# A change to a kernel

A Trainium2 kernel in Tile. Each change is traced through the code before it is run; then its result is given, and at the end why.

## The inputs

From the reference program:

~~~python
D_MODEL = 1024
BATCH = 1
SEQ = 512
DEPTH = 1
CONV_DIM = D_MODEL
CONV_KERNEL = 31
SSM_EXPAND = 2
SSM_DIM = SSM_EXPAND * D_MODEL
SSM_HEAD_DIM = 64
SSM_HEADS = SSM_DIM // SSM_HEAD_DIM
SSM_GROUPS = 4
SSM_STATE = 128
SSM_CONV = 4
SSM_CHUNK = 128
SSM_BC = 2 * SSM_GROUPS * SSM_STATE
FFN_DIM = 2816
FFN_CONV = 3
DN_ALPHA = (2 * DEPTH) ** 0.25
DN_BETA = (8 * DEPTH) ** -0.25
LN_EPS = 1e-5
RMS_EPS = 1e-5
IN_SIZES = (2 * CONV_DIM, SSM_DIM, SSM_DIM + SSM_BC, SSM_HEADS, D_MODEL, D_MODEL)
IN_DIM = sum(IN_SIZES)
DEPTH_2 = 2
N_META = 16
MIX_WIDTH = D_MODEL
ATTN_WIDTH = MIX_WIDTH // 2
CONV_WIDTH = MIX_WIDTH - ATTN_WIDTH
HEAD_DIM = 64
N_Q_HEADS = ATTN_WIDTH // HEAD_DIM
N_KV_HEADS = 2
GROUP = N_Q_HEADS // N_KV_HEADS
KV_WIDTH = N_KV_HEADS * HEAD_DIM
CONV_GROUPS = 8
CONV_K = 3
WINDOW = 128
BLOCK = 128
LEAD_PAD = BLOCK - N_META
ROPE_THETA = 500000.0
ROT_DIM = HEAD_DIM // 4
D_FF = 4 * D_MODEL
IN_WIDTH = ATTN_WIDTH + 2 * KV_WIDTH + 3 * CONV_WIDTH
def setup_inputs(seed=0):
    out = dict(first_inputs(seed))
    for name, value in second_inputs(seed + 1).items():
        if name != "x":
            out[name + "_2"] = value
    return out
def setup_inputs(seed=0):
    import zlib
    import numpy as np
    out = dict(_drawn_inputs(seed))
    spreads = {}
    factors = {'conv_dw_b': 4.177,
     'conv_ln_g': 3.74,
     'conv_ln_b': 7.72,
     'ssm_conv_b': 6.191,
     'ssm_d': 6.994,
     'ssm_norm_w': 3.715,
     'ffn_dw_b': 6.411,
     'sinks_2': 8.0}
    for name, (base, spread) in spreads.items():
        noise = np.random.default_rng([zlib.crc32(name.encode()), seed]).standard_normal(out[name].shape)
        drawn = base * np.exp(spread * noise) if base else spread * noise
        out[name] = __import__('jax').numpy.asarray(drawn.astype(out[name].dtype))
    for name, factor in factors.items():
        out[name] = (out[name] * factor).astype(out[name].dtype)
    return out
~~~

## The kernel

This version passes the check below. Parts that the changes do not touch are left out, as marked.

~~~python
from contextlib import ExitStack
import numpy as np
import concourse.bass as bass
import concourse.tile as tile
from concourse import mybir
from concourse._compat import with_exitstack
F32 = mybir.dt.float32
F32R = mybir.dt.float32r
BF16 = mybir.dt.bfloat16
I32 = mybir.dt.int32
AF = mybir.ActivationFunctionType
ALU = mybir.AluOpType
AX = mybir.AxisListType
PSUM = bass.MemoryType.PSUM
ALPHA = float(2.0 ** 0.25)
SHUF = list(range(8, 16)) + list(range(0, 8)) + list(range(16, 32))
VEC = [
    ("ln_in_g", 0, 8), ("ln_in_b", 0, 8), ("conv_dw_w", 0, 248), ("conv_dw_b", 0, 8),
    ("conv_ln_g", 0, 8), ("conv_ln_b", 0, 8), ("ssm_conv_w", 0, 96), ("ssm_conv_b", 0, 24),
    ("ssm_norm_w", 0, 16), ("ssm_d", 0, 16), ("ssm_dt_bias", 0, 1), ("ssm_a_log", 0, 1),
    ("ln1_g", 0, 8), ("ln1_b", 0, 8), ("ffn_dw_w", 0, 132), ("ffn_dw_b", 0, 44),
    ("ln2_g", 0, 8), ("ln2_b", 0, 8),
# ... lines 23 to 27 left out
VOFF = {}
NV = 0
# ... lines 30 to 32 left out
C_ID, C_ONE = 0, 128
C_COS, C_SIN = 256, 256 + 528
NC32 = 256 + 2 * 528
B_ID, B_SSD, B_ATT, B_SEL = 0, 128, 256, 512
# ... lines 37 to 39 left out
SEGX = [(16, 256, 128, 2), (272, 256, 128, 2)]
CH = 16
NBLK = 8 * 72 + 64 + 128 + 64 + 8 * 44 + 22 * 12 + 2 * (8 * 18 + 64 + 8 * 32 + 32 * 8 + 16 * 4)
NCHUNK = (NBLK + CH - 1) // CH
class Weights:
    def __init__(self, g, src, order):
        self.g, self.src, self.order = g, src, order
        self.raw, self.units, self.held = {}, {}, set()
        self.loaded = self.done = 0
    def hold(self, skip, n):
        u = (len(self.order) + 7) // 8 + skip
        assert u >= self.done, (u, self.done)
        self.held |= set(range(u, u + n))
    def load(self, parts):
        g, c = self.g, self.loaded
        self.loaded += 1
        r = self.raw[c] = g.wraw.tile([128, 2, 8, 128], F32, tag="raw", name="raw")
        src = self.src[c].rearrange("p (u k m) -> p u k m", u=2, k=8)
        n = 2 // parts
        for i in range(0, 2, n):
            g.dma(g.nc.sync, r[:, i:i + n], src[:, i:i + n])
            yield
    def _ahead(self, unit):
# ... lines 63 to 66 left out
        while self.done < min(2 * self.loaded, unit + (HAH if self.done in self.held else AHEAD)):
# ... lines 68 to 71 left out
            else:
                hi = g.whi.tile([128, 8, 128], F32R, tag="whi", name="whi")
                lo = g.wlo.tile([128, 8, 128], F32R, tag="wlo", name="wlo")
# ... lines 75 to 79 left out
    def take(self, desc):
        n = len(self.order)
        assert n < NBLK
        if n % 8 == 0:
            with self.g.tc.high_priority(offset=PRIO if n else P0):
                self._ahead(n // 8)
            self.units.pop(n // 8 - 1, None)
        self.order.append(desc)
        hi, lo = self.units[n // 8]
        return hi[:, n % 8], lo[:, n % 8]
# ... lines 90 to 92 left out
def block_kernel(ctx, tc, xin, meta, wst, wdt, vec, c32, c16, out, order):
# ... lines 94 to 96 left out
    pool = lambda n, b, **k: ctx.enter_context(tc.tile_pool(name=n, bufs=b, **k))
    const = pool("const", 1)
    g.wraw, g.whi, g.wlo = pool("wraw", 2), pool("whi", NW), pool("wlo", NW)
    pa, sm = pool("pa", NA), pool("sm", 6)
# ... lines 101 to 103 left out
    def A(name, dt=F32R):
        return new(pa, [128, 2, 528], dt, "A", name)
    def F(name, dt=F32):
        tag = FTAG.get(name, "Fe")
        return new(pfs[tag], [128, 528], dt, tag, name)
    turn = {"side": True, "pm": 0, "px": 0}
    def PM(name="pm"):
        turn["pm"] += 1
        z = not turn["side"] and turn["pm"] % 3 == 0
        return new(pz if z else pm, [128, 512], F32, "pz" if z else "pm", name)
    def PX(name="px"):
        turn["px"] += 1
        z = turn["side"] and turn["px"] % 2 == 0
        return new(pz if z else px, [128, 512], F32, "pz" if z else "px", name)
    def S(shape, name, dt=F32):
        return sm.tile(shape, dt, tag=name, name=name)
    DEP = mybir.DependencyInfo(mybir.DependencyClass.NoSync, mybir.DependencyReason.DATA)
    tags, taken, last_in = {}, set(), {}
    def new(pool_, shape, dt, tag, name):
        t = pool_.tile(shape, dt, tag=tag, name=name)
        tags[t.tensor.name] = tag
        return t
    def first(r, o):
        n = o.tensor.name
        if n in tags and n not in taken:
            taken.add(n)
            tag = tags[n]
            if tag in last_in:
                tc.add_manual_dep(r.ins, last_in[tag], DEP, reason="slot order")
            last_in[tag] = r.ins.name
        return r
    def tt(o, a, b, op):
        return first(nc.vector.tensor_tensor(o, a, b, op=op), o)
    def stt(o, a, c, b, op0, op1):
        return first(nc.vector.scalar_tensor_tensor(o, a, c, b, op0=op0, op1=op1), o)
    def ts(o, a, c, d, **k):
        return first(nc.vector.tensor_scalar(o, a, c, d, **k), o)
    def act(o, a, f, **k):
        return first(nc.scalar.activation(o, a, f, **k), o)
    def acopy(o, a):
        return first(nc.scalar.copy(o, a), o)
    def mmul(o, a, b, start, stop):
        r = first(nc.tensor.matmul(o, a, b, start=start, stop=stop), o)
        return r
    def transpose(o, a, i):
        return first(nc.tensor.transpose(o, a, i), o)
    def dma(q, o, a):
        return first(q.dma_start(o, a), o)
    def memset(o, v):
        return first(nc.vector.memset(o, v), o)
    g.dma = dma
    g.tt, g.act_copy, g.A = tt, acopy, A
    tasks = []
    def start(gen, every=0):
        t = [gen, every, every / 2]
        if every:
            tasks.append(t)
        else:
            finish(t)
        return t
    def finish(t):
        for _ in t[0]:
            pass
        if t in tasks:
            tasks.remove(t)
    def tick():
        for t in list(tasks):
            t[2] += 1
            while t[2] >= t[1]:
                t[2] -= t[1]
                if next(t[0], tasks) is tasks:
                    tasks.remove(t)
                    break
    cc = const.tile([128, C_COS], F32, tag="cc", name="cc")
    cb16 = const.tile([128, NC16], BF16, tag="cb16", name="cb16")
    vv = const.tile([128, NV], F32, tag="vv", name="vv")
    xr = []
    with tc.high_priority(offset=100000):
# ... lines 182 to 192 left out
    ident, ones = (cc[:, o:o + 128] for o in (C_ID, C_ONE))
# ... lines 194 to 197 left out
    def V(name, i=0, l=0):
        o = VOFF[name, l] + i
        return vv[:, o:o + 1]
    mhalf = const.tile([128, 4], F32, tag="mhalf", name="mhalf")
    nc.vector.memset(mhalf, -0.5)
    def rsqrt(v, p, n):
        y = S([128, 4], "rs_y")[:p, :n]
        nc.gpsimd.tensor_tensor(y, v, mhalf[:p, :n], op=ALU.pow)
        return y
    def colsum(acc, tk, nt):
        ps = PX("pcs")
        with tc.high_priority(offset=-LATE):
            for j in range(nt):
                mmul(ps[:tk, j:j + 1], acc[:, j * tk:(j + 1) * tk], ones[:, 0:1], start=True,
                     stop=True)
        return ps[:tk, :nt]
    def meansq(acc, tk, nt, width, eps):
        ps = colsum(acc, tk, nt)
        v = S([128, 4], "msv")[:tk, :nt]
        if isinstance(eps, float):
            ts(v, ps, 1.0 / width, eps, op0=ALU.mult, op1=ALU.add)
        else:
            stt(v, ps, 1.0 / width, eps, op0=ALU.mult, op1=ALU.add)
        return v
    def rstd_bcast(acc, tk, nt, width, eps):
        v = meansq(acc, tk, nt, width, eps)
        r = rsqrt(v, tk, nt)
        ps = PX("pbc")
        with tc.high_priority(offset=-LATE2):
            for j in range(nt):
                mmul(ps[:, j * tk:(j + 1) * tk], r[:, j:j + 1].to_broadcast([tk, 128]),
                     ident[:tk, :tk], start=True, stop=True)
        return ps[:, 0:nt * tk]
    def split(dst, src):
        acopy(dst[0], src)
        tt(dst[1], src, dst[0].bitcast(F32), op=ALU.subtract)
    def gemm(acts, name, segs, mt, kt0=0):
        pss = [PM() for _ in segs]
        n = len(acts)
        for k in range(n):
            hi, lo = ws.take((name, kt0 + k, mt))
            for p, (c0, cn) in zip(pss, segs):
                mmul(p[:, :cn], hi, acts[k][:, 0, c0:c0 + cn], start=(k == 0), stop=False)
                mmul(p[:, :cn], hi, acts[k][:, 1, c0:c0 + cn], start=False, stop=False)
            for p, (c0, cn) in zip(pss, segs):
                mmul(p[:, :cn], lo, acts[k][:, 0, c0:c0 + cn], start=False, stop=(k == n - 1))
            tick()
        return [p[:, :cn] for p, (c0, cn) in zip(pss, segs)]
    def gemm_ko(acts, name, ms):
        pss = [PM() for _ in ms]
        for k, x in enumerate(acts):
            for m, p in zip(ms, pss):
                hi, lo = ws.take((name, k, m))
                mmul(p, hi, x[:, 0, 0:512], start=(k == 0), stop=False)
                mmul(p, hi, x[:, 1, 0:512], start=False, stop=False)
                mmul(p, lo, x[:, 0, 0:512], start=False, stop=(k == len(acts) - 1))
        return pss
    def gemm_ab(acts, name, ms, segs, evac, then=None, kt0=0, first=None, again=False, bank=False,
                ko=False):
        n = len(acts)
        blk, pss = {}, {}
        def part(m, si, ks):
            c0, cn = segs[si][:2]
            if bank:
                if m not in pss:
                    pss[m] = PM()
                p = pss[m][:, si * cn:(si + 1) * cn]
            else:
                if (m, si) not in pss:
                    pss[m, si] = PM()
                p = pss[m, si][:, :cn]
            for k in ks:
                if (m, k) not in blk or again:
                    blk[m, k] = ws.take((name, kt0 + k, m))
                hi, lo = blk[m, k]
                mmul(p, hi, acts[k][:, 0, c0:c0 + cn], start=(k == 0), stop=False)
                mmul(p, hi, acts[k][:, 1, c0:c0 + cn], start=False, stop=False)
                mmul(p, lo, acts[k][:, 0, c0:c0 + cn], start=False, stop=(k == n - 1))
                tick()
            if ks[-1] == n - 1:
                evac(m, si, pss[m] if bank else p)
        k0 = {}
        if first is not None:
            for m in ms[:first[0]]:
                part(m, 0, range(first[1]))
                k0[m] = first[1]
            first[2]()
        for si in range(2):
            if ko:
                for k in range(n):
                    for m in ms:
                        part(m, si, [k])
            else:
                for m in ms:
                    part(m, si, range(0 if si else k0.get(m, 0), n))
            if si == 0 and then is not None:
                then()
    class Sum:
        def __init__(self, cn, late=0):
            self.late = late
            self.t, self.cn, self.n, self.prev = F("sum")[:, :cn], cn, 0, None
        def square(self, x):
            self.flush()
            if self.n == 0:
                act(self.t, x, AF.Square)
            else:
                self.prev = F("sq")[:, :self.cn]
                act(self.prev, x, AF.Square)
            self.n += 1
        def flush(self):
            if self.prev is not None:
                with tc.high_priority(offset=-self.late):
                    tt(self.t, self.t, self.prev, op=ALU.add)
                self.prev = None
            return self.t
    ALL = [(0, 512)]
    def layer_norm(tiles, seg, cb, acc=None):
        c0, cn, tk, nt = seg
        sl = slice(c0, c0 + cn)
        if acc is None:
            acc = F("lnacc")[:, :cn]
            tt(acc, tiles[0][:, sl], tiles[1][:, sl], op=ALU.add)
            for i in range(2, 8):
                tt(acc, acc, tiles[i][:, sl], op=ALU.add)
                yield
        mu = PX("pmu")[:, :cn]
        mmul(mu, ones, acc, start=True, stop=True)
        sq = Sum(cn)
        for i in range(8):
            x = tiles[i][:, sl]
            stt(x, mu, -1.0 / 1024, x, op0=ALU.mult, op1=ALU.add)
            sq.square(x)
            yield
        sq.flush()
        r = rstd_bcast(sq.t, tk, nt, 1024, 1e-5)
        for i in range(8):
            x = tiles[i][:, sl]
# ... lines 335 to 337 left out
    def run(gen):
        for _ in gen:
            pass
# ... lines 341 to 347 left out
    for q in range(4):
        with tc.high_priority(offset=STP * (5 - q)):
            for j in range(2):
                nc.vector.bn_stats(st[:, q, j, :], xr[q][:, j * 512:(j + 1) * 512])
            nc.vector.bn_aggr(mv[:, q, :], st[:, q].rearrange("p a b -> p (a b)"))
            o = slice(q, q + 1)
            ts(lv[:, o], mv[:, q, 1:2], 1e-5, None, op0=ALU.add)
            tc.keep_in_program_order(nc.gpsimd.tensor_tensor(lr[:, o], lv[:, o], mhalf[:, 0:1], op=ALU.pow))
            if q < 3:
                nc.gpsimd.tensor_tensor(nm[:, o], mv[:, q, 0:1], lr[:, o], op=ALU.mult)
                nc.gpsimd.tensor_tensor(nm[:, o], zero4[:, o], nm[:, o], op=ALU.subtract)
                act(xr[q], xr[q], AF.Identity, scale=lr[:, o], bias=nm[:, o])
            else:
                x0, x1 = (xr[q][:, j * 512:(j + 1) * 512] for j in range(2))
# ... lines 362 to 364 left out
    for f in range(9):
        if f < 8:
            ps = PX("ptr")
            for q in range(4):
                transpose(ps[:, q * 128:(q + 1) * 128], xr[q][:, f * 128:(f + 1) * 128], ident)
            t = F("xt")[:, 0:512]
            act(t, ps, AF.Identity, scale=V("ln_in_g", f), bias=V("ln_in_b", f))
            xts.append(t)
        if f:
            h_ = hA[f - 1]
            if f % 2:
                first(nc.vector.tensor_copy(h_[:, 0, 0:512], xts[f - 1]), h_)
            else:
                acopy(h_[:, 0, 0:512], xts[f - 1])
            tt(h_[:, 1, 0:512], xts[f - 1], h_[:, 0, 0:512].bitcast(F32), op=ALU.subtract)
    for name, n in (("conv_dw_w", 248), ("conv_ln_g", 8), ("conv_ln_b", 8), ("ssm_conv_w", 96),
                    ("ssm_conv_b", 24), ("ffn_dw_w", 66), ("ffn_dw_b", 22)):
        o = VOFF[name, 0]
        ts(vv[:, o:o + n], vv[:, o:o + n], 0.5, None, op0=ALU.mult)
    vts, cts = {}, {}
    def conv31(i):
        v = vts[i]
        if i % 2 == 0:
            cts["t"] = A(f"c{i}", F32)
        c = cts[i] = cts["t"][:, i % 2, 0:512]
        act(c, v, AF.Identity, scale=V("conv_dw_w", i * 31 + 30), bias=V("conv_dw_b", i))
        with tc.high_priority(offset=-CONV):
            for j in range(29, -1, -1):
                s = 30 - j
                stt(c[:, s:], v[:, :512 - s], V("conv_dw_w", i * 31 + j), c[:, s:],
                    op0=ALU.mult, op1=ALU.add)
    def glu(i):
# ... lines 397 to 403 left out
        v = vts["t"][:, i % 2, 0:512]
        act(v, pg_, AF.Tanh, scale=0.5)
        stt(v, v, 1.0, pa_, op0=ALU.add, op1=ALU.mult)
        vts[i] = v
        conv31(i)
    DT = {}
    def time_steps():
        raw = A("wdt", F32).rearrange("p a b -> p (a b)")[:, 0:1024]
        dma(nc.scalar, raw, wdt)
        wh, wl = (A(f"wdt{j}").rearrange("p a b -> p (a b)")[:, 0:1024] for j in range(2))
        split((wh, wl), raw)
        ps = PM("pdt")
        for k in range(8):
            sl = slice(k * 128, (k + 1) * 128)
            mmul(ps, wh[:, sl], hA[k][:, 0, 0:512], start=(k == 0), stop=False)
            mmul(ps, wh[:, sl], hA[k][:, 1, 0:512], start=False, stop=False)
            mmul(ps, wl[:, sl], hA[k][:, 0, 0:512], start=False, stop=(k == 7))
        yield
        w = lambda name: F(name)[:, 0:128]
        x, e, u, s = w("dtx"), w("dte"), w("dtu"), w("dts")
        for c in range(4):
            q = slice(32 * c, 32 * c + 32)
            act(x[q], ps[q, c * 128:(c + 1) * 128], AF.Identity, bias=V("ssm_dt_bias")[q])
        stt(e, x, -1.0, x, op0=ALU.mult, op1=ALU.max)
        act(e, e, AF.Exp, scale=-1.0)
        ts(u, e, 2.0, None, op0=ALU.add)
        nc.vector.reciprocal(u, u)
        tt(s, e, u, op=ALU.mult)
        tt(e, s, s, op=ALU.mult)
        ts(u, e, 1.0 / 17, 1.0 / 15, op0=ALU.mult, op1=ALU.add)
        for n in (13, 11, 9, 7, 5, 3, 1):
            tt(u, u, e, op=ALU.mult)
            ts(u, u, 1.0 / n, None, op0=ALU.add)
        tt(u, u, s, op=ALU.mult)
        ts(x, x, 0.0, None, op0=ALU.max)
        stt(x, u, 2.0, x, op0=ALU.mult, op1=ALU.add)
        ah = S([128, 1], "ahead")
        act(ah, V("ssm_a_log"), AF.Exp)
# ... lines 442 to 445 left out
        tok = const.tile([128, 4, 4, 32], F32, tag="tok", name="tok")
        dtT, nacs, dtds, cd = (tok[:, i] for i in range(4))
        pt = PX("pdt2")
        transpose(pt[:, 0:128], x, ident)
        transpose(pt[:, 128:256], u, ident)
        pv = pt[:, 0:256].rearrange("p (i c h) -> p i c h", i=2, c=4)
        first(nc.vector.tensor_copy(dtT, pv[:, 0]), dtT)
        ts(nacs, pv[:, 1], -1.0, None, op0=ALU.mult)
        ahl = F("ahl", BF16)[:, 0:512]
        b16 = F("dtb", BF16)[:, 0:128]
# ... lines 456 to 462 left out
        yield
        pl = PX("plast")
        mmul(pl[:, 0:128], ident[:, 127:128].to_broadcast([128, 128]), nacs.rearrange("p c h -> p (c h)"), start=True, stop=True)
        plv = pl[:, 0:128].rearrange("p (c h) -> p c h", c=4)
        act(cd, plv, AF.Exp, scale=-1.0)
        tt(dtds, nacs, plv, op=ALU.subtract)
        act(dtds, dtds, AF.Exp)
        tt(dtds, dtT, dtds, op=ALU.mult)
        DT["t"] = ahl, dtT, nacs, dtds, cd
    XG, YN = {}, {}
    def xbc_tile(m, dst):
        ps, = gemm(hA, "w_in", ALL, 32 + m)
        act(dst, ps, AF.Identity, scale=V("ssm_conv_w", m * 4 + 3), bias=V("ssm_conv_b", m))
        for j in (2, 1, 0):
            s = 3 - j
            stt(dst[:, s:], ps[:, :512 - s], V("ssm_conv_w", m * 4 + j), dst[:, s:],
                op0=ALU.mult, op1=ALU.add)
        th = F("th")[:, 0:512]
        act(th, dst, AF.Tanh)
        stt(dst, th, 1.0, dst, op0=ALU.add, op1=ALU.mult)
    def ssd_in(gr):
        bc = A(f"bc{gr}", F32)
        xbc_tile(16 + gr, bc[:, 0, 0:512])
        xbc_tile(20 + gr, bc[:, 1, 0:512])
        xs = [A(f"x{gr}_{j}", F32) for j in range(2)]
        for j in range(4):
            xbc_tile(4 * gr + j, xs[j // 2][:, j % 2, 0:512])
        XG[gr] = (bc, xs)
    def ssd_core(gr):
        ahl, dtT, nacs, dtds, cd = DT["t"]
        bc, xs_ = XG[gr]
        bT, cT = bc[:, 0, 0:512], bc[:, 1, 0:512]
        pcb = PX("pcb")
        for c in range(4):
            sl = slice(c * 128, (c + 1) * 128)
            mmul(pcb[:, sl], bT[:, sl], cT[:, sl], start=True, stop=True)
        cbs = F("cbs")[:, 0:512]
        acopy(cbs, pcb)
        pbt = PX("pbt")
        for c in range(3):
            transpose(pbt[:, c * 128:(c + 1) * 128], bT[:, c * 128:(c + 1) * 128], ident)
        btok = F("btok")[:, 0:384]
        acopy(btok, pbt[:, 0:384])
        pend = []
        def flush():
            while pend:
                pend.pop(0)()
        for hf in range(2):
            X = xs_[hf]
# ... lines 512 to 516 left out
            for cp in range(2):
                pt = PX("ptx")
                for c in range(2):
                    for t in range(2):
                        cs = (2 * cp + c) * 128
                        transpose(pt[:, (2 * c + t) * 128:(2 * c + t + 1) * 128],
                                            X[:, t, cs:cs + 128], ident)
                pv = pt.rearrange("p (c h q) -> p c h q", c=2, h=4)
                bb = lambda a, n: a[:, 2 * cp:2 * cp + n, h0:h0 + 4, None].to_broadcast([128, n, 4, 64])
                tt(v4(xt[:, 2 * cp:2 * cp + 2]), pv, bb(dtT, 2), op=ALU.mult)
                n = 2 if cp == 0 else 1
                tt(v4(xd[:, 2 * cp:2 * cp + n]), pv[:, 0:n], bb(dtds, n), op=ALU.mult)
            yield
            for c in range(3):
                ps = PX("pst")[:, 0:256]
                mmul(ps, btok[:, c * 128:(c + 1) * 128], xd[:, c, :], start=True, stop=True)
                if c == 0:
                    acopy(pr[:, 0, :], ps)
                else:
                    pq = pr[:, c, :].rearrange("p (h q) -> p h q", h=4)
                    tt(pq, pr[:, c - 1, :].rearrange("p (h q) -> p h q", h=4),
                       cd[:, c, h0:h0 + 4, None].to_broadcast([128, 4, 64]), op=ALU.mult)
                    tt(pr[:, c, :], pr[:, c, :], ps, op=ALU.add)
            yield
            for t in range(2):
                h = h0 + 2 * t
                flush()
                pE = PX("pE")[:, 0:384]
                for r in range(2):
                    mmul(pE[64 * r:64 * r + 64], sel[:, h + r:h + r + 1].to_broadcast([128, 64]),
                         ahl[:, 128:512], start=True, stop=True)
                e = F("e")[:, 0:384]
                act(e, pE, AF.Exp)
                po = PX("po")[:, 0:384]
                for c in range(3):
                    mmul(po[:, c * 128:(c + 1) * 128], pr[:, c, 128 * t:128 * t + 128],
                         cT[:, (c + 1) * 128:(c + 2) * 128], start=True, stop=True)
                tt(e, e, po, op=ALU.mult)
                x_ = X[:, t, 0:512]
                d = V("ssm_d", 4 * gr + 2 * hf + t)
                stt(x_[:, 128:512], x_[:, 128:512], d, e, op0=ALU.mult, op1=ALU.add)
                act(x_[:, 0:128], x_[:, 0:128], AF.Copy, scale=d)
                decs = []
                for r in range(2):
                    pA = PX("pA")
                    mmul(pA, sel[:, h + r:h + r + 1].to_broadcast([128, 128]), ahl, start=True,
                         stop=False)
                    mmul(pA, identb, mask_ssd, start=False, stop=True)
                    dec = F("dec")[:, 0:512]
                    for c in range(4):
                        sl = slice(c * 128, (c + 1) * 128)
                        act(dec[:, sl], pA[:, sl], AF.Exp, bias=nacs[:, c, h + r:h + r + 1])
                    tt(dec, dec, cbs, op=ALU.mult)
                    decs.append(dec)
                    if r == 0:
                        yield
                def products(t=t, decs=decs, xt=xt, x_=x_):
                    py = PX("py")
                    for c in range(4):
                        sl = slice(c * 128, (c + 1) * 128)
                        for r in range(2):
                            hc = 64 * (2 * t + r)
                            mmul(py[64 * r:64 * r + 64, sl], xt[:, c, hc:hc + 64], decs[r][:, sl],
                                 start=True, stop=True)
                    tt(x_, x_, py, op=ALU.add)
                pend.append(products)
                yield
        flush()
    def ssd_gate(gr):
        _, xs_ = XG.pop(gr)
        acc = F("zacc")[:, 0:512]
        for j in range(4):
            ps, = gemm(hA, "w_in", ALL, 16 + 4 * gr + j)
            y = xs_[j // 2][:, j % 2, 0:512]
            th = F("zth")[:, 0:512]
            act(th, ps, AF.Tanh, scale=0.5)
            stt(th, th, 1.0, ps, op0=ALU.add, op1=ALU.mult)
            stt(y, th, 0.5, y, op0=ALU.mult, op1=ALU.mult)
            if j == 0:
                act(acc, y, AF.Square)
# ... lines 597 to 601 left out
    def ssd_norm(gr, acc, xs_):
        r = rstd_bcast(acc, 128, 4, 512, 1e-5)
        for j in range(4):
            y = xs_[j // 2][:, j % 2, 0:512]
            stt(y, y, V("ssm_norm_w", 4 * gr + j), r, op0=ALU.mult, op1=ALU.mult)
            yn = A(f"yn{gr}_{j}")
            split((yn[:, 0, 0:512], yn[:, 1, 0:512]), y)
            YN[4 * gr + j] = yn
            yield
    CN = {}
    def conv_norm():
        def cb(i):
            x = cts[i]
            w = F("cw")[:, 0:512]
            act(w, x, AF.Identity, scale=V("conv_ln_g", i), bias=V("conv_ln_b", i))
            act(x, x, AF.Tanh, scale=V("conv_ln_g", i), bias=V("conv_ln_b", i))
            stt(x, x, 1.0, w, op0=ALU.add, op1=ALU.mult)
            CN[i] = A(f"cn{i}")
            split((CN[i][:, 0, 0:512], CN[i][:, 1, 0:512]), x)
            del cts[i]
        yield from layer_norm([cts[i] for i in range(8)], (0, 512, 128, 4), cb)
    gate = {}
    def gate_tile(which, m):
        pg, = gemm(hA, "w_in", ALL, 56 + 8 * which + m)
        if which == 1:
            t = F("gb")[:, 0:512]
        else:
            if m % 2 == 0:
                gate["t"] = A(f"ga{m}", F32)
            t = gate["t"][:, m % 2, 0:512]
        act(t, pg, AF.Tanh, scale=0.5)
        gate[which, m] = t
    part = {}
    def ssm_out(half, m):
        ps, = gemm([YN[8 * half + k] for k in range(8)], "w_ssm_out", ALL, m, kt0=8 * half)
        if half == 0:
            if m % 2 == 0:
                part["t"] = A(f"part{m}", F32)
            part[m] = part["t"][:, m % 2, 0:512]
            acopy(part[m], ps)
        else:
            t = gate.pop((1, m))
            tt(part[m], part[m], ps, op=ALU.add)
            stt(part[m], t, 1.0, part[m], op0=ALU.add, op1=ALU.mult)
    mix = []
    def conv_out(m):
        ps, = gemm([CN[k] for k in range(8)], "w_conv_out", ALL, m)
        t = gate.pop((0, m))
        stt(t, t, 1.0, ps, op0=ALU.add, op1=ALU.mult)
        tt(t, t, part[m], op=ALU.add)
        x = A(f"mix{m}")
        act(x[:, 0, 0:512], t, AF.Copy, scale=0.5)
        stt(x[:, 1, 0:512], t, 0.5, x[:, 0, 0:512].bitcast(F32), op0=ALU.mult, op1=ALU.subtract)
        mix.append(x)
    for i in range(8):
        glu(i)
        if i == DTI:
            start(time_steps(), EV['dt'])
    ssd_in(0)
    t = start(ssd_core(0), EV['core0'])
    ssd_in(1)
    finish(t)
    n0 = ssd_gate(0)
    t = start(ssd_core(1), EV['core1'])
    ssd_in(2)
    finish(t)
    n = ssd_gate(1)
    t = start(ssd_core(2), EV['core2'])
    gate_tile(0, 0)
    gate_tile(0, 1)
    finish(n0)
    finish(n)
    for m in range(8):
        ssm_out(0, m)
    finish(t)
    n0 = ssd_gate(2)
    ssd_in(3)
    t = start(ssd_core(3), EV['core3'])
    for m in range(2, 8):
        gate_tile(0, m)
    finish(t)
    n = ssd_gate(3)
    gate_tile(1, 0)
    gate_tile(1, 1)
    finish(n0)
    finish(n)
    turn["side"] = False
    t = start(conv_norm(), EV['cn'])
    for m in range(8):
        if m < 6:
            gate_tile(1, m + 2)
        ssm_out(1, m)
    finish(t)
    ws.hold(8, 6)
    for m in range(8):
        conv_out(m)
    RS = {}
    def residual(m, si, ps):
        if m % 2 == 0 and si == 0:
            RS["t"] = A(f"r{m}", F32)
        if si == 0:
            RS[m] = RS["t"][:, m % 2, :]
        c0, cn = SEG512[si][:2]
        r = RS[m][:, 16 + c0:16 + c0 + cn]
        s = hA[m].bitcast(F32)
        stt(r, s[:, 0, c0:c0 + cn], ALPHA, ps, op0=ALU.mult, op1=ALU.add)
        stt(r, s[:, 1, c0:c0 + cn], ALPHA, r, op0=ALU.mult, op1=ALU.add)
        if m == 0:
            RS["acc", si] = F("racc")[:, 0:256]
        elif m == 1:
            tt(RS["acc", si], RS[0][:, 16 + c0:16 + c0 + cn], r, op=ALU.add)
        else:
            tt(RS["acc", si], RS["acc", si], r, op=ALU.add)
    def x_seg(si):
        c0, cn, tk, nt = SEG512[si]
        return 16 + c0, cn, tk, nt
    def ln1(si):
        c0, cn, _, _ = SEG512[si]
        def cb(i):
            x = RS[i][:, 16 + c0:16 + c0 + cn]
            hi, lo = hA[i][:, 0, c0:c0 + cn], hA[i][:, 1, c0:c0 + cn]
            act(hi, x, AF.Identity, scale=V("ln1_g", i), bias=V("ln1_b", i))
            ts(x, x, V("ln1_g", i), V("ln1_b", i), op0=ALU.mult, op1=ALU.add)
            tt(lo, x, hi.bitcast(F32), op=ALU.subtract)
        yield from layer_norm([RS[i] for i in range(8)], x_seg(si), cb, RS["acc", si])
    ws.hold(8, 6)
    pend = []
    gemm_ab(mix, "w_o", range(8), SEG512, residual, lambda: pend.append(start(ln1(0), EV['ln1'])))
    pend.append(start(ln1(1)))
    def conv3(dst, ps, m):
        act(dst, ps, AF.Identity, scale=V("ffn_dw_w", m * 3 + 2), bias=V("ffn_dw_b", m))
        for j in (1, 0):
            s = 2 - j
            stt(dst[:, s:], ps[:, :512 - s], V("ffn_dw_w", m * 3 + j), dst[:, s:],
                op0=ALU.mult, op1=ALU.add)
    ff, cgs = [], {}
    def up_evac(m, si, ps):
        if si == 0:
            return
        if m < 22:
            cg = cgs[m] = F("cg")[:, 0:512]
            conv3(cg, ps, m)
            th = F("fth")[:, 0:512]
            act(th, cg, AF.Tanh)
            stt(cg, th, 1.0, cg, op0=ALU.add, op1=ALU.mult)
        else:
            cv = F("cv")[:, 0:512]
# ... lines 749 to 751 left out
            split((f[:, 0, 16:528], f[:, 1, 16:528]), cv)
            ff.append(f)
    ms = [m for i in range(22) for m in (i, 22 + i)]
    finish(pend.pop(0))
    gemm_ab(hA, "w_ffn_up", ms[:FU], SEG512, up_evac, lambda: finish(pend.pop(0)), bank=True, ko=KF)
    for m in ms[FU:]:
        ps, = gemm(hA, "w_ffn_up", ALL, m)
        up_evac(m, 1, ps)
    def pre_tile(i, nxt, sl, sq):
        gain, l, dst = nxt["gain"], nxt["layer"], nxt["acts"]
        x, hi, lo = h[i][:, sl], dst[i][:, 0, sl], dst[i][:, 1, sl]
        act(hi, x, AF.Copy, scale=V(gain, i, l))
        stt(lo, x, V(gain, i, l), hi.bitcast(F32), op0=ALU.mult, op1=ALU.subtract)
        sq.square(x)
    def pre_scale(sq, si, seg, nxt):
        c0, cn, tk, nt = seg
        sq.flush()
        yield
        if nxt["square"]:
            v = meansq(sq.t, tk, nt, 1024, 1e-6)
            nxt["eps", si] = S([128, 4], "eps")[:tk, :nt]
            stt(nxt["eps", si], v, 1e-6, v, op0=ALU.mult, op1=ALU.mult)
        else:
            acopy(nxt["rb"][:, c0:c0 + cn], rstd_bcast(sq.t, tk, nt, 1024, 1e-6))
    def ln2(si):
        c0, cn, tk, nt = x_seg(si)
        seg = SEG528[si]
        sl = slice(seg[0], seg[0] + seg[1])
        sq = Sum(264, SUML)
        def cb(i):
            act(h[i][:, c0:c0 + cn], h[i][:, c0:c0 + cn], AF.Identity, scale=V("ln2_g", i),
                bias=V("ln2_b", i))
            if si == 0:
                dma(nc.sync, h[i][:, 0:16], meta[:, i * 16:(i + 1) * 16])
            pre_tile(i, pre, sl, sq)
        yield from layer_norm(h, (c0, cn, tk, nt), cb, RS["acc", si])
        scales.append(start(pre_scale(sq, si, seg, pre), EV['ps']))
    def post_pre(fs, sums, segs, si, gain, l, nxt, eps):
        c0, cn, tk, nt = segs[si]
        sl = slice(c0, c0 + cn)
        sums[si].flush()
        r = rstd_bcast(sums[si].t, tk, nt, 1024, eps(si))
        sq = Sum(cn, SUML)
        for i in range(8):
            f = fs[i][:, sl]
            stt(f, f, V(gain, i, l), r, op0=ALU.mult, op1=ALU.mult)
            tt(h[i][:, sl], h[i][:, sl], f, op=ALU.add)
            if nxt is None:
                dma(nc.sync if i % 2 else nc.scalar, out[i, :, c0 - 16:c0 - 16 + cn], h[i][:, sl])
            else:
                pre_tile(i, nxt, sl, sq)
            yield
        if nxt is not None:
            scales.append(start(pre_scale(sq, si, segs[si], nxt), EV['ps']))
    def normed(ys, gain, l, seg, dst):
        c0, cn, tk, nt = seg
        sl = slice(c0, c0 + cn)
        sq = Sum(cn)
        for i in range(4):
            sq.square(ys[i][:, sl])
        sq.flush()
        r = rstd_bcast(sq.t, tk, nt, 512, 1e-6)
        for i in range(4):
            y = ys[i][:, sl]
            stt(y, y, V(gain, i, l), r, op0=ALU.mult, op1=ALU.mult)
            split((dst[i][:, 0, sl], dst[i][:, 1, sl]), y)
            if i % 2:
                yield
    def attention(l, Q, K, vt, vm, yP, norm, norms):
        def unit(b, pr):
            if b == 0:
                q0, nq, k0, nk, j0 = 0, 16, 0, 16, 128
            elif b == 1:
                q0, nq, k0, nk, j0 = 16, 128, 0, 144, 112
            else:
                q0, nq, k0, nk, j0 = 16 + 128 * (b - 1), 128, 16 + 128 * (b - 2), 256, 0
            sc = [PX("psc")[:nq, 0:2 * nk].rearrange("p (i k) -> p i k", i=2) for _ in range(2)]
            for i in range(2):
                for j, (a, kk) in enumerate(((0, 0), (1, 0), (0, 1))):
                    for r in range(2):
                        ro = slice(64 * r, 64 * r + 64)
                        mmul(sc[r][:, i, :], Q[2 * pr + i][ro, a, q0:q0 + nq],
                             K[ro, kk, k0:k0 + nk], start=(j == 0), stop=(j == 2))
            ex = []
            for r in range(2):
                so = VOFF["sinks", l] + 4 * pr + 2 * r
                sk = vv[:nq, so:so + 2]
                st = S([128, 6, 2], "att")
                m, nm, es, sm_, den = (st[:nq, j, :] for j in range(5))
                p = F("p")[:nq, 0:2 * nk].rearrange("p (i k) -> p i k", i=2)
                for i in range(2):
                    first(nc.vector.tensor_tensor_reduce(
                        p[:, i, :], sc[r][:, i, :], mask_att[:nq, j0:j0 + nk], 0.125,
                        sk[:, i:i + 1], op0=ALU.add, op1=ALU.max, accum_out=m[:, i:i + 1]), p)
                ts(nm, m, -1.0, None, op0=ALU.mult)
                tt(es, sk, m, op=ALU.subtract)
                for i in range(2):
                    act(p[:, i, :], p[:, i, :], AF.Exp, bias=nm[:, i:i + 1],
                        accum_out=sm_[:, i:i + 1])
                act(es, es, AF.Exp)
                ex.append((p, es, sm_, den))
            yield
            if b < 2:
# ... lines 855 to 858 left out
            for p, es, sm_, den in ex:
                tt(den, sm_, es, op=ALU.add)
                nc.vector.reciprocal(den, den)
                for i in range(2):
                    ts(p[:, i, :], p[:, i, :], den[:, i:i + 1], None, op0=ALU.mult)
                pt = PX("ppt")
                pT = F("pT")[:, 0:512]
                for j, (o, n, _) in enumerate(kbs):
                    for i in range(2):
                        c = (2 * j + i) * 128
                        transpose(pt[:n, c:c + nq], p[:, i, o:o + n], ident[:nq, :nq])
                v3 = lambda t, j, n: t[:n, 256 * j:256 * j + 256].rearrange("p (i q) -> p i q", i=2)[:, :, :nq]
                if b < 2:
                    for j, (o, n, _) in enumerate(kbs):
                        acopy(v3(pT, j, n), v3(pt, j, n))
                else:
                    acopy(pT, pt)
                pTs.append(pT)
            yield
            po = PX("po")
            for i in range(2):
                for j, (o, n, v) in enumerate(kbs):
                    for r in range(2):
                        mmul(po[64 * r:64 * r + 64, 128 * i:128 * i + nq], v[:n, 64 * r:64 * r + 64],
                             pTs[r][:n, (2 * j + i) * 128:(2 * j + i) * 128 + nq],
                             start=(j == 0), stop=(j == len(kbs) - 1))
# ... lines 885 to 887 left out
        live = []
        for n in range(len(units) + LAG + LAG2):
            if n >= LAG + LAG2:
                run(live[n - LAG - LAG2])
            if n < len(units):
                live.append(unit(*units[n]))
                next(live[n])
            if LAG <= n < len(units) + LAG:
                next(live[n - LAG])
            if n >= LAG + LAG2 and units[n - LAG - LAG2] == (2, 1):
                norms.append(start(norm(0), EV['an']))
            yield
        norms.append(start(norm(1)))
    def operand(gain, layer, square, acts):
        return {"gain": gain, "layer": layer, "square": square, "acts": acts[:8],
                "rb": None if square else F("rb")}
    h, scales = [], []
    pre = operand("mix_pre_g", 0, False, ff)
    for m in range(4):
        ps, = gemm(ff, "w_ffn_down", [(16, 512)], m)
        for si in range(2):
            residual(m, si, ps[:, 256 * si:256 * si + 256])
    def begin_ln2():
        h.extend(RS[i] for i in range(8))
        pend.append(start(ln2(0), EV['ln2']))
    ws.hold(22, WI)
    gemm_ab(ff, "w_ffn_down", range(4, 8), SEGX, residual, begin_ln2, again=True)
    pend.append(start(ln2(1)))
    S528 = [(0, 264), (264, 264)]
    for l in range(2):
        psegs = SEG528 if l == 0 else SEGX
        gsegs = [(c0, cn) for (c0, cn, _, _) in psegs]
        one = S528 if l == 0 else [(16, 512)]
        w_in, w_out, w_up, w_down = (f"{n}{l}" for n in ("w_in_2_", "w_out_2_", "w_up_2_", "w_down_2_"))
        trig = A("trig", F32)
        dma(nc.sync, trig.rearrange("p a b -> p (a b)"), c32[:, C_COS:C_COS + 1056])
        cos, sin = trig[:, 0, :], trig[:, 1, :]
        acts, rb = pre["acts"], pre["rb"]
        qkv, qkv_pair = {}, {}
        def qkv_tile(m):
            if m // 2 not in qkv_pair:
                qkv_pair[m // 2] = A("qkv", F32)
            return qkv_pair[m // 2][:, m % 2, :]
        def proj(dst, p, c0, cn):
            tt(dst[:, c0:c0 + cn], p, rb[:, c0:c0 + cn], op=ALU.mult)
        def rope(x, sl):
            sw = F("rsw")
            first(nc.vector.stream_shuffle(sw[:, sl], x[:, sl], SHUF), sw)
            tt(x[:, sl], x[:, sl], cos[:, sl], op=ALU.mult)
            tt(sw[:, sl], sw[:, sl], sin[:, sl], op=ALU.mult)
            tt(x[:, sl], x[:, sl], sw[:, sl], op=ALU.add)
        KV = {}
        def qkv_done(m):
            x = qkv.pop(m)
            if m == 4:
                rope(x, slice(0, 528))
                K = KV["k"] = A("k")
                split((K[:, 0, :], K[:, 1, :]), x)
            elif m == 5:
                vt = F("vt")[:, 0:512].rearrange("p (b d) -> p b d", b=4)
                vm = const.tile([16, 128], F32, tag="vm", name="vm")
                KV["v"] = vt, vm
                pt = PX("pvt")
                for b in range(4):
                    transpose(pt[:, b * 128:(b + 1) * 128], x[:, 16 + b * 128:144 + b * 128], ident)
                acopy(vt.rearrange("p b d -> p (b d)"), pt)
                pt = PX("pvm")
                transpose(pt[:16, 0:128], x[:, 0:16], ident)
                acopy(vm, pt[:16, 0:128])
            else:
                sl = slice(0 if l == 0 else 16, 528)
                rope(x, sl)
                q = A(f"q{m}")
# ... lines 961 to 963 left out
        def qkv_evac(m, si, ps):
            wait.append((m, si, ps))
            if m == 4:
                return
# ... lines 968 to 986 left out
        norms = []
        turn["side"] = True
        att = start(attention(l, [KV[i] for i in range(4)], KV["k"], *KV["v"], yP,
                              lambda si: normed(ya, "attn_out_g", l, psegs[si], yn[0:4]), norms), EV['att'])
        cP = [A(f"yc{i}", F32) for i in range(2)]
        yc = [cP[i // 2][:, i % 2, :] for i in range(4)]
        sl = slice(one[0][0], 528)
        ws.hold(12, WO)
        for j in range(4):
# ... lines 996 to 1000 left out
            y = yc[j]
            act(y, u, AF.Copy, scale=V("conv_w", j * 3 + 2, l))
            for k in (1, 0):
                s = 2 - k
                stt(y[:, s:], u[:, :528 - s], V("conv_w", j * 3 + k, l), y[:, s:],
                    op0=ALU.mult, op1=ALU.add)
            bg = F("cbg")
# ... lines 1008 to 1015 left out
        o = [oP[i // 2][:, i % 2, :] for i in range(8)]
        sums = [Sum(psegs[si][1]) for si in range(2)]
        def out_evac(m, si, ps):
            c0, cn = gsegs[si]
            acopy(o[m][:, c0:c0 + cn], ps)
            sums[si].square(ps)
        pre = operand("mlp_pre_g", l, True, yn)
        ws.hold(8, UP)
        post = lambda si: pend.append(start(post_pre(o, sums, psegs, si, "mix_post_g", l, pre, lambda si: 1e-6),
                                            EV['post'] * (1 - si)))
        gemm_ab(yn, w_out, range(8), gsegs, out_evac, lambda: post(0),
                first=(FO, 4, lambda: [run(normed(yc, "conv_out_g", l, psegs[si], yn[4:8]))
                                     for si in range(2)]))
        post(1)
        mlp = pre
        acts = mlp["acts"]
        fP = [A(f"f{i}", F32) for i in range(4)]
        f = [fP[i // 2][:, i % 2, :] for i in range(8)]
        fsums = None
        for half in range(2):
            r2 = {}
            def up_evac2(m, si, ps, sg=gsegs):
                c0, cn = sg[si]
                if m not in r2:
                    r2[m] = A(f"r2_{m}")
                x = r2[m]
                t = F("relu")[:, :cn]
                act(t, ps, AF.Relu)
                act(x[:, 0, c0:c0 + cn], t, AF.Square)
                tt(t, t, t, op=ALU.mult)
                tt(x[:, 1, c0:c0 + cn], t, x[:, 0, c0:c0 + cn].bitcast(F32), op=ALU.subtract)
            ms = list(range(16 * half, 16 * half + 16))
            if half == 0:
                finish(pend.pop(0))
                gemm_ab(acts, w_up, ms[:UP], gsegs, up_evac2, lambda: finish(pend.pop(0)), ko=KO)
            for m in (ms[UP:] if half == 0 else ms):
                for si, p in enumerate(gemm(acts, w_up, one, m)):
                    up_evac2(m, si, p, one)
            ra = [r2[m] for m in ms]
            def down_evac(m, si, ps, sg=gsegs):
                c0, cn = sg[si]
                fm = f[m][:, c0:c0 + cn]
                if half == 0:
                    acopy(fm, ps)
                else:
                    tt(fm, fm, ps, op=ALU.add)
                    fsums[si].square(fm)
            while scales:
                finish(scales.pop(0))
            if half == 1:
                fsums = [Sum(psegs[si][1]) for si in range(2)]
            sg = gsegs if half else one
            for m in range(4 if half else 8):
                for si, p in enumerate(gemm(ra, w_down, sg, m, kt0=16 * half)):
                    down_evac(m, si, p, sg)
        pre = operand("mix_pre_g", 1, False, ra) if l == 0 else None
        if l == 0:
            ws.hold(16, WI)
        post = lambda si: pend.append(start(post_pre(f, fsums, psegs, si, "mlp_post_g", l, pre,
                                                     lambda si: mlp["eps", si]),
                                            EV['post2'] * (1 - si)))
        gemm_ab(ra, w_down, range(4, 8), gsegs, down_evac, lambda: post(0), kt0=16, again=True)
        post(1)
    while pend:
        finish(pend.pop(0))
    assert len(order) == NBLK, (len(order), NBLK)
WI, UP, WO, FO, FU = 5, 4, 6, 6, 6
KO, KF, KI = 1, 0, 0
PRIO, P0, STP, CONV = 300, 10, 1000, 3000
SUML, LATE, LATE2 = 10, 40, 60
AHEAD, HAH, LAG, LAG2 = 1, 3, 1, 1
DTI = 1
EV = {"dt": 16, "core0": 6, "core1": 3, "core2": 7, "core3": 6, "cn": 4.5, "sn": 10, "att": 9,
      "ln1": 3, "ps": 4, "an": 4, "ln2": 0, "post": 5, "post2": 1.5}
NA, NW = 33, 2
NF = {"Fe": 4, "Fc": 4, "Fs": 6}
FTAG = {n: "Fc" for n in ("sum", "sq", "diag", "racc", "lnacc", "rb", "cw")}
FTAG.update({n: "Fs" for n in ("cbs", "btok", "e", "dec", "p", "pT", "vt", "ahl", "dtb")})
def _constants():
    import ml_dtypes
    c = np.zeros((128, NC32), np.float32)
    c[:, C_ID:C_ID + 128] = np.eye(128)
    c[:, C_ONE:C_ONE + 128] = 1.0
    pos = np.arange(528, dtype=np.float32)
    inv = np.power(np.float32(500000.0), -np.arange(0, 16, 2, dtype=np.float32) / np.float32(16))
    ang = (pos[:, None] * inv[None, :]).astype(np.float32)
    cos, sin = np.cos(ang).T, np.sin(ang).T
    c[:, C_COS:C_COS + 528] = 1.0
    for r in (0, 64):
        c[r:r + 8, C_COS:C_COS + 528] = cos
        c[r + 8:r + 16, C_COS:C_COS + 528] = cos
        c[r:r + 8, C_SIN:C_SIN + 528] = -sin
        c[r + 8:r + 16, C_SIN:C_SIN + 528] = sin
    b = np.zeros((128, NC16), np.float32)
    b[:, B_ID:B_ID + 128] = np.eye(128)
    s = np.arange(128)
    m = np.where(s[:, None] <= s[None, :], 0.0, -1e30)
    b[:, B_SSD:B_SSD + 128] = m
    for p in range(96):
        b[p, B_SEL + p % 32] = 1.0
    j = np.arange(256)
    m = np.where((j[None, :] <= s[:, None] + 128) & (j[None, :] > s[:, None]), 0.0, -1e30)
    b[:, B_ATT:B_ATT + 256] = m
    return c, b.astype(ml_dtypes.bfloat16)
_PERM = np.concatenate([np.r_[64 * i:64 * i + 64, 64 * (4 + i):64 * (4 + i) + 64] for i in range(4)])
def _vectors(inp):
    v = np.zeros((128, NV), np.float32)
    def put(name, l, a):
        v[:, VOFF[name, l]:VOFF[name, l] + a.shape[1]] = a
    cols = lambda a: a.reshape(-1, 128).T
    taps = lambda a: a.reshape(a.shape[0], -1, 128).transpose(2, 1, 0).reshape(128, -1)
# ... lines 1127 to 1134 left out
    for n in ("ssm_dt_bias", "ssm_a_log"):
        put(n, 0, np.tile(inp[n][0], 4)[:, None])
    for l in range(2):
        for n in ("mix_pre_g", "conv_out_g", "mix_post_g", "mlp_pre_g", "mlp_post_g"):
            put(n, l, cols(inp[n + "_2"][l]))
        put("attn_out_g", l, cols(inp["attn_out_g_2"][l][_PERM]))
# ... lines 1141 to 1160 left out
def _build():
    import concourse.bacc as _bacc
    nc = _bacc.Bacc("TRN2", target_bir_lowering=False, num_devices=1)
    shapes = [("xin", (512, 1024), F32), ("meta", (128, 128), F32), ("wst", (NCHUNK, 128, CH * 128), F32),
              ("wdt", (128, 1024), F32), ("vec", (128, NV), F32), ("c32", (128, NC32), F32),
              ("c16", (128, NC16), BF16)]
    args = [nc.dram_tensor(n, s, d, kind="ExternalInput").ap() for n, s, d in shapes]
    args.append(nc.dram_tensor("out", (8, 128, 512), F32, kind="ExternalOutput").ap())
    order = []
    with tile.TileContext(nc) as tc:
        block_kernel(tc, *args, order)
    return nc, order
def kernel(**inputs):
# ... lines 1174 to 1178 left out
    arrays = {
# ... lines 1180 to 1182 left out
        "wdt": np.ascontiguousarray(np.tile(wd, (1, 1, 4)).reshape(128, 1024)),
# ... lines 1184 to 1189 left out
~~~

## The check

Each version is built for the chip and then run in the instruction-level simulator with its race detector on. The run must end, and the outputs must be finite and agree with the reference within bounds. A version can fail by a data race, a semaphore race, a deadlock, NaN or inf, wrong values, a read of memory that it has not written, or a refusal by the build. The simulator fills memory that was never written with NaN and refuses most reads of bytes that still belong to an earlier tile. Tile gives a tile its slot at its first write; tiles of one tag take their slots in the order in which the code first writes them, while other ready work may be reordered; a deadlock over slots is found when the kernel is built. The race detector takes semaphore waits and drains, with what follows from them, as order. Queue order serves between TensorE's matmuls and transposes, except in the row-tile case below; on another engine it does not order a compute instruction's write after an earlier compute instruction's read, whatever the distance. It also counts as data races, when nothing orders them, two engines on one PSUM bank and 32-partition quadrant, reads included; two matmuls from different row tiles of one tiling mode into one bank and quadrant; and two Pool instructions in which different Q7 cores both read or both write the same 16 partitions, the cores being counted from each operand's start partition. A wait on an engine's compute instruction covers its earlier compute instructions. Most reads of SBUF or PSUM bytes last written under another tensor's name are refused, padding included.

## Change 1, to the kernel above

~~~diff
--- before.py
+++ after.py
@@ -695,10 +695,11 @@
     ws.hold(8, 6)
     for m in range(8):
         conv_out(m)
-    RS = {}
+    RS, hP = {}, []
     def residual(m, si, ps):
         if m % 2 == 0 and si == 0:
             RS["t"] = A(f"r{m}", F32)
+            hP.append(RS["t"])
         if si == 0:
             RS[m] = RS["t"][:, m % 2, :]
         c0, cn = SEG512[si][:2]
@@ -803,6 +804,32 @@
             yield
         if nxt is not None:
             scales.append(start(pre_scale(sq, si, segs[si], nxt), EV['ps']))
+    def last(fs, fP, sums, seg, gain, l, eps):
+        c0, cn, tk, nt = seg
+        sl = slice(c0, c0 + cn)
+        ps = PX("pcs")[:tk, :nt]
+        for t in (sums.t, sums.prev):
+            for j in range(nt):
+                mmul(ps[:, j:j + 1], t[:, j * tk:(j + 1) * tk], ones[:, 0:1], start=(t is sums.t),
+                     stop=(t is sums.prev))
+        v = S([128, 4], "msv")[:tk, :nt]
+        stt(v, ps, 1.0 / 1024, eps, op0=ALU.mult, op1=ALU.add)
+        r = rsqrt(v, tk, nt)
+        for i in range(8):
+            act(fs[i][:, sl], fs[i][:, sl], AF.Copy, scale=V(gain, i, l))
+        pb = PX("pbc")[:, 0:cn]
+        for j in range(nt):
+            mmul(pb[:, j * tk:(j + 1) * tk], r[:, j:j + 1].to_broadcast([tk, 128]), ident[:tk, :tk],
+                 start=True, stop=True)
+        for i in range(4):
+            f2, h2 = fP[i][:, :, sl], hP[i][:, :, sl]
+            tt(f2, f2, pb[:, None, :].to_broadcast([128, 2, cn]), op=ALU.mult)
+            if i < 2:
+                first(nc.gpsimd.tensor_tensor(h2, h2, f2, op=ALU.add), h2)
+            else:
+                tt(h2, h2, f2, op=ALU.add)
+            dma(nc.sync if i % 2 else nc.scalar,
+                out[2 * i:2 * i + 2, :, c0 - 16:c0 - 16 + cn].rearrange("i p c -> p i c"), h2)
     def normed(ys, gain, l, seg, dst):
         c0, cn, tk, nt = seg
         sl = slice(c0, c0 + cn)
@@ -1075,9 +1102,11 @@
                                                      lambda si: mlp["eps", si]),
                                             EV['post2'] * (1 - si)))
         gemm_ab(ra, w_down, range(4, 8), gsegs, down_evac, lambda: post(0), kt0=16, again=True)
-        post(1)
+        if l == 0:
+            post(1)
     while pend:
         finish(pend.pop(0))
+    last(f, fP, fsums[1], psegs[1], "mlp_post_g", 1, mlp["eps", 1])
     assert len(order) == NBLK, (len(order), NBLK)
 WI, UP, WO, FO, FU = 5, 4, 6, 6, 6
 KO, KF, KI = 1, 0, 0
~~~

### Trace

1. The hunks, in order.
 - Hunk 1: `RS, hP = {}, []`, and in `residual`, `hP.append(RS["t"])` under `if m % 2 == 0 and si == 0`. It keeps Python handles on F32 tiles of tag "A" (pool `pa`, `NA` = 33 slots, each [128, 2, 528]).
 - Hunk 2: a new `last(fs, fP, sums, seg, gain, l, eps)`. It touches two PX banks ("pcs", "pbc"), the `sm` tiles "msv" and "rs_y", pairs `fP[i]` and `hP[i]` for i = 0..3, Pool adds for i < 2, and four DMAs to `out`.
 - Hunk 3: `post(1)` only for l == 0, then after the `pend` loop a call `last(f, fP, fsums[1], psegs[1], "mlp_post_g", 1, mlp["eps", 1])`.

2. Hunk 1: how often does the append run, and which tiles does `hP[0..3]` name?
 - `residual` is passed to `gemm_ab(mix, "w_o", range(8), SEG512, residual, ...)`. With si = 0 and m = 0, 2, 4, 6 it appends r0, r2, r4, r6 of the first residual. With si = 1 there is no append. The length is then 4.
 - `residual` runs again after the FFN. The loop `for m in range(4)` calls it for both si, so m = 0 and m = 2 append at si = 0. Then `gemm_ab(ff, "w_ffn_down", range(4, 8), SEGX, residual, ...)` appends at m = 4 and 6. The length is then 8.
 - Each of these calls also makes a fresh tile through `RS["t"] = A(f"r{m}", F32)`. No printed line empties `hP`.
 - `h.extend(RS[i] for i in range(8))` runs in `begin_ln2`, after all of m = 4..7 at si = 0, so `h` holds views of the second four tiles, which are `hP[4..7]`.
 - `last` uses `hP[i]` for i in range(4), which are the first four tiles, the ones that `ln1` normalised. They are not the stream `h`.

3. What does the late read do to the lifetime of those four tiles?
 - Before the change, their last accessors are in `ln1(0)` and `ln1(1)`, where `cb` writes `ts(x, x, ...)` and then reads x in `tt(lo, x, hi...)`. After that the slots return to the pool, before most of the FFN.
 - After the change, `h2 = hP[i][:, :, sl]` is read and written at the very end of the program. Tile releases a tile only after all its accessors, so four slots of tag "A" stay taken from `w_o` to the end.

4. Does tag "A" still have enough slots?
 - First, are `hA` and `ff` in that pool? Their creating lines are left out. The printed pools in bytes per partition: A is 33 × 4224 = 139392; raw is 2 × 8192 = 16384; whi and wlo are 2 × 4096 each, 16384 together; the F tags are (4 + 4 + 6) × 2112 = 29568. The sum is 201728, before constants and small tiles.
 - The Trainium skill gives about 208 KiB usable on trn2, so at most about 11,100 bytes remain. Eight `hA` tiles of two 512-column F32R halves need at least 32768, and 22 `ff` tiles far more. Both indexed as [:, 0 or 1, columns], both must therefore share the "A" slots.
 - Live during the up projection: `hA` 8 tiles. Every `gemm(hA, "w_ffn_up", ALL, m)` reads all eight, and the second `residual` reads `s = hA[m].bitcast(F32)` afterwards.
 - `ff` grows by one tile at each m >= 22. `ms` interleaves i and 22 + i, so there are 22 appends. Every `w_ffn_down` product needs all 22 of them (`n = len(acts)`), so none is released before the first output is complete.
 - Before the change: 8 + 22 = 30, plus r0 of the second residual makes 31. At m = 2 the tiles hA[0] and hA[1] have been released, so the count does not rise above 31. It fits in 33.
 - After the change: 8 + 4 + 22 = 34.

5. Walk of the slots at the shortage.
 - First ff tile: 8 hA + 4 old r + 1 ff = 13 of these live. Middle, eleventh: 23. Twenty-first: 33, full. Twenty-second: a 34th slot is asked for by its first write in `split((f[:, 0, 16:528], ...), cv)`.
 - Can any of the 33 be released first? The `hA` tiles wait for the second `residual`, which needs a `w_ffn_down` sum that reads ff[21]. The 21 ff tiles wait for the same products. The four old r tiles wait for `last`, which needs `fP` and `fsums` of layer 1, all downstream of that sum.
 - Can `last` be scheduled earlier? Its operands `pb` and `f2` depend on those later results, and the `first` helper ties the first writes of a tag to the order of the code. The cycle closes: ff[21] waits for a release that waits for ff[21].

6. Hunk 2, the column sums: does the accumulation hold?
 - `psegs[1]` for l = 1 is SEGX[1] = (272, 256, 128, 2), so tk = 128 and nt = 2.
 - Is `sums.prev` set? `fsums[1].square(ps)` runs for m = 0..7, each call flushing the previous one, so after m = 7 `prev` holds the last square and `t` the other seven. It is not None.
 - Matmuls in order: t, j = 0, start=True; t, j = 1, start=True; prev, j = 0, start=False; prev, j = 1, start=False. Both columns lie in one bank and the same four quadrants.
 - The Trainium skill states that a starting matmul clears the written bits of the whole 2 KiB bank over the quadrants it writes. The second one clears column 0's bit. The third then overwrites column 0, leaving only tile m = 7's squares. Column 1 adds correctly.
 - Tokens of the first 128 of that segment would get a mean square from one tile of eight. That is a second fault.

7. Hunk 2, the remaining operands.
 - `tt(f2, f2, pb[:, None, :]...)` has one PSUM input on Vector. The Pool add has only SBUF operands, both pairs at partition 0. `rsqrt` on Pool reads SBUF `v`, written by `stt`.
 - `eps` is `mlp["eps", 1]`, set by `pre_scale` with `square` True; those tasks are finished by `while scales`. The [tk, 2] shapes agree.
 - The output DMA covers out[2i:2i+2, :, 256:512] as (128, 2, 256) against h2 of the same shape; partitions stay in dim 0.
 - Columns 272..527 of the old r tiles were written by `residual`, so the read would be of written but stale values: wrong numbers, not NaN.

8. Hunk 3: l = 0 keeps `post(1)`. For l = 1, `post(0)` is still in `pend` and drained before `last`, writing columns 16..271 of `out`; `last` writes the other half, with no overlap.

9. Weighing. Two faults remain at run time: the stale `hP` tiles and the overwritten column 0. The extended lifetime comes earlier: it asks for a 34th slot of 33 while the schedule is made, and no order of the ready work frees one. The forecast is a slot deadlock found when the kernel is built.

Verdict before the run: it deadlocks (chance of passing: 2 in 100).

### Result

The version deadlocked.

~~~text
DeadlockException: Deadlock detected!
Tile ff43_7458 (needed by I-7459, InstTensorCopy from kernel.py::144) is waiting for a slot of tag 'A' of pool 'pa' (bufs=33); all of that tag's slots are held by ff22_5907, ff23_5970, ff24_6033, ff25_6108, ff26_6183, ff27_6258, ff28_6333, ff29_6408, ff30_6483, ff31_6558, ff32_6633, ff33_6708, ff34_6783, ff35_6858, ff36_6933, ff37_7008, ff38_7083, ff39_7158, ff40_7233, ff41_7308, ff42_7383, h0_110, h1_111, h2_112, h3_113, h4_114, h5_115, h6_116, h7_117, r0_5064, r2_5131, r4_5194, r6_5257.
Tile whi_7654 (needed by I-7656, InstTensorCopy from kernel.py::144) is waiting for a slot of tag 'whi' (without tag= or offset=, a tile's tag is its name) of pool 'whi' (bufs=2); all of that tag's slots are held by whi_7523, whi_7617.
Tile raw_7710 (needed by I-7711, InstDMACopy from kernel.py::151) is waiting for a slot of tag 'raw' (without tag= or offset=, a tile's tag is its name) of pool 'wraw' (bufs=2); all of that tag's slots are held by raw_7587, raw_7652.
If the tiles on a line above must be live at the same time, raise bufs= for their tag or give some of them another tag.
  line 1205, in kernel: nc, order = _build()
  line 1199, in _build: with tile.TileContext(nc) as tc:
~~~

## Trying a fix

Steps 2 to 5 found this: r0_5064, r2_5131, r4_5194 and r6_5257 are the stale `hP[0..3]`; with h0 to h7 and ff22 to ff42 they fill 33 slots, so ff43_7458 waits. `hP` must name the second residual's tiles. Step 6's cleared column also needs mending.

~~~diff
--- before.py
+++ after.py
@@ -809,6 +809,6 @@
         sl = slice(c0, c0 + cn)
         ps = PX("pcs")[:tk, :nt]
-        for t in (sums.t, sums.prev):
-            for j in range(nt):
+        for j in range(nt):
+            for t in (sums.t, sums.prev):
                 mmul(ps[:, j:j + 1], t[:, j * tk:(j + 1) * tk], ones[:, 0:1], start=(t is sums.t),
                      stop=(t is sums.prev))
@@ -930,4 +930,5 @@
                 "rb": None if square else F("rb")}
     h, scales = [], []
+    hP.clear()
     pre = operand("mix_pre_g", 0, False, ff)
     for m in range(4):
~~~

Clearing `hP` before the second residual leaves exactly the four pairs that `h` views, so the first four tiles are released after `ln1` and step 4's count returns to 31 of 33. Each column now closes its sum before the next start clears bits, not data. No tile is added. What remains is untested code in `last`: the middle-axis broadcast of `pb`, the Pool adds and the final DMAs, any of which could show a fault that the deadlock hid. Chance of passing: 86 in 100.

The patched version passed the check.

The run confirms that the two hunks together build and agree with the reference in the check; the patched version was not run on a chip. `hP.clear()` cures the deadlock, and the change's late pair reads, Pool adds and four DMAs all remain. The loop order was not run alone, so its need rests on the clearing rule. Trimming `hP` to its last four entries in `begin_ln2` would also serve.

## Why change 1 failed

The deciding rule is Tile's, and the message shows it at work: a tile keeps its slot until all its accessors are done, so an index into a Python list decides how long a slot is held. Before the change nothing touched the first residual's tiles after `ln1`, which left room for all of `ff`.

The second fault follows from the Trainium skill's page on PSUM: a starting matmul clears the written bits of its whole bank over the quadrants that it writes, and leaves the data. Two columns of one bank in the same quadrant may therefore not have open sums together if both use a start. `colsum` was safe because each of its columns is one matmul that both starts and stops.

On a chip. The build stops while the instructions are being ordered, so no program exists and nothing reaches a chip.

The trace in hindsight. Steps 2 to 5 decided it: two runs of `residual`, eight entries, and 8 + 4 + 22 = 34 against 33.

Step 4 inferred that `hA` and `ff` share tag 'A' from a space sum, because their creating lines are left out; the message settles that they do. One detail of step 8 is false: columns 16..271 are those of `h`, while `post_pre` writes `out` from `c0 - 16`, so `post(0)` writes columns 0..255 of `out`. That `last` does not overlap it still holds, and the verdict does not rest on it. Step 6 also misquotes a call: `fsums[1].square(ps)` does not stand in the code. `down_evac` calls `fsums[si].square(fm)`, so the squares are of the sum of both halves in `fm`. What `t` and `prev` hold after m = 7, seven squares and the last one, is as the step says.

The wrong values of step 6 and the stale values of step 7 were never run, since the build stopped first. The patched version has neither: each column's sum is finished before the next one starts, and `hP` names the tiles that `h` views.

To carry over. When a change keeps a Python handle to a pooled tile for use much later, count how often the appending function runs and which tile the index names, then add the slots that this late use holds to the live count at the tag's fullest point.
